# A change to a kernel

A Trainium2 kernel in raw Bass. Each change is traced through the code before it is run; then its result is given, and at the end why.

## The inputs

From the reference program:

~~~python
D_MODEL = 1024
BATCH = 1
SEQ = 1024
DEPTH = 1
CHUNK = 64
Q_BLOCK = 128
HEAD_DIM = D_MODEL // 16
N_HEADS_DIFF = D_MODEL // 256
N_HEADS_SB = D_MODEL // 128
DIFF_QK_WIDTH = N_HEADS_DIFF * 2 * HEAD_DIM
DIFF_V_WIDTH = N_HEADS_DIFF * 2 * HEAD_DIM
SB_WIDTH = N_HEADS_SB * HEAD_DIM
N_BRANCHES = 2
IN_WIDTH = 2 * DIFF_QK_WIDTH + DIFF_V_WIDTH + 3 * SB_WIDTH + N_BRANCHES * D_MODEL
D_FF = ((8 * D_MODEL // 3 + 255) // 256) * 256
CONV_WIDTH = 3
N_BUCKETS = 32
MAX_DISTANCE = 128
NORM_EPS = 1e-6
kernel_name = "hybrid_diff_stickbreak_convffn_block"
_drawn_inputs = setup_inputs
def setup_inputs(seed: int = 0) -> dict:
    key = jax.random.key(seed)
    ks = jax.random.split(key, 20)
    f32 = jnp.float32
    nrm = lambda k, shape, s: jax.random.normal(k, shape, f32) * s
    return {
        "x": nrm(ks[0], (BATCH, SEQ, D_MODEL), 1.0),
        "norm_mix_g": 1.0 + nrm(ks[1], (DEPTH, D_MODEL), 0.02),
        "w_in": nrm(ks[2], (DEPTH, D_MODEL, IN_WIDTH), D_MODEL ** -0.5),
        "diff_lambda_q1": nrm(ks[3], (DEPTH, HEAD_DIM), 0.1),
        "diff_lambda_k1": nrm(ks[4], (DEPTH, HEAD_DIM), 0.1),
        "diff_lambda_q2": nrm(ks[5], (DEPTH, HEAD_DIM), 0.1),
        "diff_lambda_k2": nrm(ks[6], (DEPTH, HEAD_DIM), 0.1),
        "diff_subln_g": 1.0 + nrm(ks[7], (DEPTH, 2 * HEAD_DIM), 0.02),
        "rel_bias": nrm(ks[8], (N_BUCKETS, N_HEADS_DIFF), 0.5),
        "w_branch_diff": nrm(ks[9], (DEPTH, DIFF_V_WIDTH, D_MODEL), DIFF_V_WIDTH ** -0.5),
        "w_branch_sb": nrm(ks[10], (DEPTH, SB_WIDTH, D_MODEL), SB_WIDTH ** -0.5),
        "w_out": nrm(ks[11], (DEPTH, D_MODEL, D_MODEL), D_MODEL ** -0.5),
        "norm_ffn_g": 1.0 + nrm(ks[12], (DEPTH, D_MODEL), 0.02),
        "w_ffn_up": nrm(ks[13], (DEPTH, D_MODEL, 2 * D_FF), D_MODEL ** -0.5),
        "ffn_conv_w": nrm(ks[14], (DEPTH, CONV_WIDTH, D_FF), CONV_WIDTH ** -0.5),
        "ffn_conv_b": nrm(ks[15], (DEPTH, D_FF), 0.02),
        "w_ffn_down": nrm(ks[16], (DEPTH, D_FF, D_MODEL), D_FF ** -0.5),
        "norm_final_g": 1.0 + nrm(ks[17], (D_MODEL,), 0.02),
    }
def setup_inputs(seed=0):
    import zlib
    import numpy as np
    out = dict(_drawn_inputs(seed))
    spreads = {}
    factors = {'norm_mix_g': 2.876,
     'diff_lambda_q1': 4.769,
     'diff_lambda_k1': 3.463,
     'diff_lambda_q2': 8.0,
     'diff_subln_g': 6.245,
     'norm_ffn_g': 4.03,
     'ffn_conv_b': 5.586,
     'norm_final_g': 2.871}
    for name, (base, spread) in spreads.items():
        noise = np.random.default_rng([zlib.crc32(name.encode()), seed]).standard_normal(out[name].shape)
        drawn = base * np.exp(spread * noise) if base else spread * noise
        out[name] = __import__('jax').numpy.asarray(drawn.astype(out[name].dtype))
    for name, factor in factors.items():
        out[name] = (out[name] * factor).astype(out[name].dtype)
    return out
~~~

## The kernel

This version passes the check below. Parts that the changes do not touch are left out, as marked.

~~~python
from contextlib import ExitStack
import numpy as np
import concourse.bass as bass
from concourse import mybir
P = 128
D = 1024
S = 1024
KT = D // P
HD = D // 16
NPAIR = 4
CHUNK = 64
QK_W = 512
# ... lines 13 to 21 left out
STRIP = 256
# ... lines 23 to 37 left out
def build(nc, t, out):
    ctx = ExitStack()
    scopes = [ctx]
    def sb(name, shape, dtype=f32):
        return scopes[-1].enter_context(nc.sbuf_tensor(name, shape, dtype))
    def sem(name):
        return ctx.enter_context(nc.semaphore(name))
# ... lines 45 to 49 left out
    with ctx:
        PS = ctx.enter_context(nc.psum_tensor("PS", [P, 8, 512], f32))
        ident = sb("ident", [P, P])
# ... lines 53 to 59 left out
        g_sub_s = sb("g_sub_s", [P, 1])
# ... lines 61 to 63 left out
        eps = sb("eps", [P, 1])
# ... lines 65 to 76 left out
        y_s = scratch("y_s", [2 * NPAIR, P, S])
        rel_s = scratch("rel_s", [NPAIR, P * TW])
        bias_s = scratch("bias_s", [NPAIR, P, TW])
        class Slots:
            def __init__(self, name):
                self.loaded = [sem(f"{name}_loaded{i}") for i in range(2)]
                self.hi = sem(f"{name}_hi")
                self.lo = sem(f"{name}_lo")
        def slot_load(w, par, src, split=None):
            if split is not None:
                nc.sync.wait_ge(w.hi, split)
# ... lines 88 to 90 left out
        def slot_hi(w, par, arrivals, used=None):
# ... lines 92 to 94 left out
            nc.scalar.activation(WS[:, par, 0, :], RAW[:, par, :], ACT.Copy).then_inc(w.hi, 1)
        def slot_lo(w, par, split):
            nc.gpsimd.wait_ge(w.hi, split)
            nc.gpsimd.tensor_tensor(WS[:, par, 1, :], RAW[:, par, :],
                                    WS[:, par, 0, :].bitcast(f32), ALU.subtract).then_inc(w.lo, 1)
        def raw3(par, parts=KT):
            return RAW[:, par, :].rearrange("p (k c) -> p k c", k=parts)
        def slot_view(par, parts=KT):
            return WS[:, par, :, :].rearrange("p h (k c) -> p h k c", k=parts)
# ... lines 104 to 109 left out
        def block_mm(ws, b, x, o, kts):
            for n, k in enumerate(kts):
                wk = [ws[:, i, k, b * P:(b + 1) * P] for i in range(2)]
                for half in range(2):
                    last = mm3(PS[:, o + half, :], wk,
                               [x[i][:, k, half * 512:half * 512 + 512] for i in range(2)],
                               n == 0, n == len(kts) - 1)
            return last
        class Norm:
            def __init__(self, name, gain, xn, dst, junk_bank, banks_):
                self.sq, self.rms, self.rs = sem(f"{name}_sq"), sem(f"{name}_rms"), sem(f"{name}_rs")
                self.xn_ready, self.tr = sem(f"{name}_xn"), sem(f"{name}_tr")
                self.hi, self.lo = sem(f"{name}_hi"), sem(f"{name}_lo")
                self.gain, self.xn, self.dst, self.junk, self.banks = gain, xn, dst, junk_bank, banks_
            def square(self, x, b):
                if b:
                    nc.scalar.wait_ge(self.sq, b)
                nc.scalar.activation(banks(self.junk), x, ACT.Square,
                                     accum_out=ssq[:, b:b + 1]).then_inc(self.sq, 1)
            def root(self, half):
                nc.scalar.wait_ge(self.sq, 4 * half + 4)
                nc.scalar.activation(rms[:, 4 * half:4 * half + 4], ssq[:, 4 * half:4 * half + 4],
                                     ACT.Sqrt, bias=eps[:, 0:1], scale=1.0 / D).then_inc(self.rms, 1)
            def scale(self, half, x):
                nc.vector.wait_ge(self.rms, half + 1)
                nc.vector.reciprocal(rstd[:, 4 * half:4 * half + 4],
                                     rms[:, 4 * half:4 * half + 4]).then_inc(self.rs, 1)
                nc.vector.wait_ge(self.rs, half + 1)
                for b in range(4):
                    r = 4 * half + b
                    nc.vector.tensor_scalar(self.xn(r), x(r), rstd[:, r:r + 1], None,
                                            ALU.mult).then_inc(self.xn_ready, 1)
            def transpose(self, half):
                nb = len(self.banks)
                for k in range(KT):
# ... lines 145 to 149 left out
                    for b in range(4):
                        last = nc.tensor.transpose(PS[:, self.banks[n % nb], b * P:(b + 1) * P],
                                                   self.xn(4 * half + b)[:, k * P:(k + 1) * P],
                                                   ident[:, :])
                    last.then_inc(self.tr, 1)
            def split_hi(self, half):
                for k in range(KT):
                    n = half * KT + k
                    nc.scalar.wait_ge(self.tr, n + 1)
                    nc.scalar.activation(self.dst[:, 0, k, half * 512:half * 512 + 512],
                                         PS[:, self.banks[n % len(self.banks)], :], ACT.Copy,
                                         scale=self.gain[:, k:k + 1]).then_inc(self.hi, 1)
            def split_lo(self, half):
                for k in range(KT):
                    n = half * KT + k
                    nc.vector.wait_ge(self.hi, n + 1)
                    nc.vector.scalar_tensor_tensor(
                        self.dst[:, 1, k, half * 512:half * 512 + 512],
# ... lines 168 to 176 stand in the diff
                RAW = sb("RAW", [P, 2, SLOT])
                w = Slots("w_in")
                w_in = t["w_in"][0].rearrange("(k p) c -> p k c", p=P)
                s_id = sem("st_identity")
                s_const = sem("st_const")
                s_mem = sem("st_masks")
                s_x = [sem(f"st_x{b}") for b in range(KT)]
                s_cd = sem("st_dve")
# ... lines 185 to 190 left out
                with Scope():
                    X1 = sb("X1", [P, KT, D])
                    rel_b = sb("rel_b", [NB, NPAIR])
                    onehot = sb("onehot", [NB, TW])
                    rel_w = sb("rel_w", [NB, NPAIR, P])
                    rel_rows = sb("rel_rows", [P, NPAIR, TW])
                    bias_tile = sb("bias_tile", [P, NPAIR, TW])
# ... lines 198 to 203 left out
                    with nc.Block() as block:
                        @block.sync
                        def _(sp):
                            for b in range(0, KT, 2):
                                sp.dma_start(X1[:, b, :], t["x"][0, b * P:(b + 1) * P, :]).then_inc(s_x[b], 16)
                            for ap, src in (
# ... lines 210 to 216 left out
                            ):
                                sp.dma_start(ap, src).then_inc(s_const, 16)
# ... lines 219 to 223 left out
                            for h in range(NPAIR):
# ... lines 225 to 230 left out
                        def _(act):
# ... lines 232 to 250 left out
                            nc.scalar.activation(suffix[:, :], suffix_f[:, :], ACT.Copy).then_inc(s_ca, 1)
                            nc.scalar.activation(prefix[:, :], suffix_f[:, :], ACT.Copy,
                                                 scale=-1.0, bias=1.0).then_inc(s_ca, 1)
                            nc.scalar.activation(ident_b[:, :], ident[:, :], ACT.Copy).then_inc(s_ca, 1)
                        @block.gpsimd
                        def _(pool):
                            pool.memset(ident[:, :], 0.0).then_inc(s_id, 1)
                            pool.memset(eps[:, :], EPS).then_inc(s_id, 1)
# ... lines 259 to 273 left out
                            pool.wait_ge(s_relld, 16 * NPAIR)
# ... lines 275 to 277 left out
                        def _(dve):
                            dve.wait_ge(s_relb, 32)
                            nc.vector.tensor_copy(rel_w[:, :, :], rel_b[:, :].rearrange("b (h a) -> b h a", a=1)
                                                  .to_broadcast((NB, NPAIR, P))).then_inc(s_cd, 1)
                            for h in range(NPAIR):
                                dve.wait_ge(s_relmm, h + 1)
                                nc.vector.tensor_scalar(rel_rows[:, h, :], PS[:, 2 + h % 4, 0:TW],
                                                        PS[:, 2 + h % 4, 0:1], None, ALU.subtract).then_inc(s_cd, 1)
# ... lines 286 to 289 left out
                            nc.vector.tensor_tensor(lam_p[:, :, :], lam_v[:, 0:4:2, :], lam_v[:, 1:4:2, :],
                                                    ALU.mult).then_inc(s_cd, 1)
                            dve.wait_ge(s_cd, 6)
                            nc.vector.tensor_reduce(lam_s[:, :], lam_p[:, :, :], AX.X, ALU.add).then_inc(s_cd, 1)
# ... lines 294 to 296 left out
                            nc.vector.tensor_scalar(g_sub_s[:, :], g_sub[:, :], 1.0 - LAMBDA_INIT, None,
                                                    ALU.mult).then_inc(s_cd, 1)
# ... lines 299 to 324 left out
                def stacks(flat):
                    at = [flat[:, i * 2 * S:(i + 1) * 2 * S] for i in range(4)]
                    return [a.rearrange("p (n s) -> p n s", n=2) for a in at[:3]] + [at[3]]
                d_stack = stacks(DS[:, :])
                VD = d_stack[3].rearrange("p (b h a d) -> p b h a d", b=KT, a=2, h=2)
# ... lines 330 to 345 left out
                with nc.Block() as block:
# ... lines 347 to 377 left out
                    def _(dve):
                        with dve.Fori(0, 2) as br:
                            for q in range(NQ):
                                par = q % 2
                                if q < 4:
                                    for b in range(2):
                                        dve.wait_ge(s_hi, br * EV + (2 * q + b + 1))
                                        at = b * 2 * S
# ... lines 386 to 396 left out
                    def _(pool):
                        def strips(br, last):
                            for q in range(NQ):
# ... lines 400 to 403 left out
                                src = stage[par].rearrange("p (b s) -> p b s", b=2).bitcast(f32)
# ... lines 405 to 415 left out
                    def _(pe):
                        with pe.Fori(0, 2) as br:
                            for q in range(NQ):
# ... lines 419 to 421 left out
                                if q < 4:
                                    for b in range(2):
                                        e = 2 * q + b
                                        pe.wait_ge(s_lo, br * EV + max(e - 1, 0))
                                        block_mm(ws, b, hx, 2 * b, range(KT)).then_inc(s_mm, 1)
                                else:
                                    for b in range(KT):
                                        pe.wait_ge(s_lo, br * EV + (8 + (q - 4) * KT + b - 1))
                                        for k in range(KT):
                                            last = mm3(PS[:, b % 4, 0:STRIP],
                                                       [hx[i][:, k, b * P:(b + 1) * P] for i in range(2)],
                                                       [ws[:, i, k, :] for i in range(2)], k == 0, k == KT - 1)
                                        last.then_inc(s_mm, 1)
# ... lines 435 to 440 left out
            d_st = [sem(f"at_d_stored{i}") for i in range(2)]
# ... lines 442 to 446 left out
            b_yt, b_y, b_st = sem("at_b_y_tmp"), sem("at_b_y"), sem("at_b_stored")
# ... lines 448 to 451 left out
            MR = sb("MR", [P, 6 * S], f32r)
            WG = sb("WG", [P, 2, 2, KT, P], f32r)
# ... lines 454 to 461 left out
            AT = MR[:, 0:4 * S].rearrange("p (h j q) -> p h j q", h=2, j=KT)
# ... lines 463 to 479 left out
            GB = 7
# ... lines 481 to 497 left out
            def b_loads(eng, i):
                qk_loads(eng, i, 12, 8, b_stack, b_ld)
                for half in range(2):
                    eng.dma_start(b_stack[3][:, half * S:(half + 1) * S].bitcast(f32),
                                  v_s[1, :, bass.ds(i, 1), half * S:(half + 1) * S].rearrange("p i s -> p (i s)")
                                  ).then_inc(b_ld, 16)
            def gate_cols(b, i=0):
                return w_in[:, :, bass.ds(i * (-NPAIR * P) + (t["w_in"].shape[2] - P - b * P), P)]
# ... lines 506 to 513 left out
            def y_rows(blk, a, b):
                return y_s[bass.ds(blk, 1), :, a:b].rearrange("i p s -> p (i s)")
            with nc.Block() as block:
                @block.sync
                def _(sp):
# ... lines 519 to 523 left out
                    def gate_steps(i, g):
                        if g - 1 in ends_at:
                            x = ends_at[g - 1]
                            sp.wait_ge(g_ev, i * NGH + (x + 1))
                            blk = i * -NPAIR + (15 - x // 2)
                            sp.dma_start(gate_s[bass.ds(blk, 1), :, (x % 2) * 512:(x % 2) * 512 + 512]
                                         .rearrange("a p s -> p (a s)"), GS[:, x % 2, :]).then_inc(g_st[x % 2], 16)
                            if x % 2:
                                b = x // 2 + 3
                                sp.wait_ge(g_lo, i * NPAIR + b)
                                sp.dma_start(RG[:, :, :], gate_cols(b, i)).then_inc(g_ld, 16)
                    def pair(i, more):
                        for g in range(ND):
                            gate_steps(i, g)
                            if g >= 4 and g % 2 == 0:
                                o = (g - 4) // 2
                                sp.wait_ge(d_oe, i * 4 + (o + 1))
# ... lines 541 to 546 stand in the diff
                                s = tiles[step - 3][0]
                                sp.wait_ge(b_y, i * 4 + (2 * s + 2))
                                sp.dma_start(y_rows(i + NPAIR, s * 512, (s + 1) * 512), YB[:, :]).then_inc(b_st, 16)
                        if more:
                            b_loads(sp, i + 1)
                    with sp.Fori(0, NPAIR - 1) as i:
# ... lines 553 to 559 stand in the diff
                @block.tensor
                def _(pe):
                    st, mh, ml, _ = d_stack
                    sst, smh, sml, _ = b_stack
                    def gates(i, g):
                        for x, k in units_at.get(g, []):
                            b, half = divmod(x, 2)
                            if k == 0:
                                pe.wait_ge(g_ev, i * NGH + x)
                                if half == 0:
                                    pe.wait_ge(g_lo, i * NPAIR + (b + 1))
                            last = mm3(PS[:, GB, :], [WG[:, b % 2, h, k, :] for h in range(2)],
                                       [hx[h][:, k, half * 512:half * 512 + 512] for h in range(2)],
                                       k == 0, k == KT - 1)
                            if k == KT - 1:
                                last.then_inc(g_mm, 1)
                    with pe.Fori(0, NPAIR) as i:
                        pe.wait_ge(d_ld, i * 176 + 176)
                        pe.wait_ge(b_y, i * 4)
                        for step in range(ND):
                            if step < NQB:
                                for n in range(2):
                                    if step:
                                        pe.wait_ge(d_ex, i * 16 + (2 * step + n - 1))
                                    for c in range(0, width(step), 512):
# ... lines 585 to 588 left out
                                        last = nc.tensor.matmul(score_view(n, c, e), q, ml[:, n, c:e],
                                                                start=False, stop=True)
                                    last.then_inc(d_sc, 1)
                            if step >= 4 and step % 2 == 0:
# ... lines 593 to 596 left out
                                for j in range(2 * g + 2):
                                    last = mm3(PS[:, 6, 0:G2], [VD[:, j, h].rearrange("p a d -> p (a d)")
                                                                for h in range(2)],
                                               [AT[:, h, j, :] for h in range(2)], j == 0, j == 2 * g + 1)
                                last.then_inc(d_o, 1)
                            if 2 <= step < NQB + 2:
                                qb = step - 2
                                pe.wait_ge(d_a, i * NQB + (qb + 1))
                                for x, js in enumerate(fulls[qb]):
# ... lines 606 to 608 left out
                                    for j in js:
                                        last = nc.tensor.transpose(
                                            PS[:, 4 + v % 2, (j - js[0]) * P:(j - js[0] + 1) * P],
                                            PR[:, qb % 2, 0, j * P:(j + 1) * P], ident[:, :])
                                    last.then_inc(d_tr, 1)
# ... lines 614 to 616 left out
                        for step in range(B0, NT + 2):
# ... lines 618 to 625 left out
                            if 0 <= step < NT:
# ... lines 627 to 631 left out
                                for h in range(2):
                                    last = nc.tensor.matmul(PS[:, 2 + a, c:], suffix[:, :],
# ... lines 634 to 636 left out
                                last.then_inc(b_ti, 1)
                            if 0 <= step + 4 < NT:
# ... lines 639 to 646 left out
                                last = nc.tensor.matmul(z, k, sml[:, a, s * 512 + c:(s + 1) * 512],
                                                        start=False, stop=True, skip_group_check=True)
                                r = j - 4 * s
                                if r >= 0:
                                    m = c if r == 3 else r * P
                                    e = (r + 1) * P
                                    last = nc.tensor.matmul(PS[:, a, m:e], ident_b[:, :],
                                                            neg_mask[:, 2 * P - (e - m):], start=False,
                                                            stop=True, skip_group_check=True)
                                last.then_inc(b_z, 1)
                            gates(i, ND + step - B0)
                            if step >= 2:
# ... lines 659 to 663 left out
                                for h in range(2):
                                    last = nc.tensor.matmul(
# ... lines 666 to 669 left out
                                last.then_inc(b_av, 1)
                def gate_split_hi(i, b):
                    nc.scalar.wait_ge(g_ld, i * (16 * NPAIR) + 16 * (b + 3))
                    nc.scalar.activation(WG[:, b % 2, 0], RG[:, :, :], ACT.Copy).then_inc(g_hi, 1)
                @block.scalar
                def _(act):
                    act.preload_act_table_set("natural_log_exp_and_others")
                    for n in range(2):
                        act.wait_ge(g_ld, 16 * (n + 1))
                        nc.scalar.activation(WG[:, n, 0], RG[:, :, :], ACT.Copy).then_inc(g_hi, 1)
                    def gates(i, g):
                        if g - 1 in ends_at:
                            x = ends_at[g - 1]
                            act.wait_ge(g_mm, i * NGH + (x + 1))
                            act.wait_ge(g_st[x % 2], i * (16 * NPAIR) + 16 * (x // 2))
                            nc.scalar.activation(GS[:, x % 2, :], PS[:, GB, :], ACT.Copy).then_inc(g_ev, 1)
                            if x % 2:
                                gate_split_hi(i, x // 2)
                    with act.Fori(0, NPAIR) as i:
                        for step in range(ND):
                            gates(i, step)
                            if step < NQB:
                                for n in range(2):
# ... lines 693 to 696 left out
                                    nc.scalar.activation(PR[:, step % 2, n, 0:width(step)],
                                                         score_view(n, 0, width(step)), ACT.Exp,
                                                         bias=nmax[:, u % 4:u % 4 + 1],
# ... lines 700 to 746 left out
                def _(dve):
                    with dve.Fori(0, NPAIR) as i:
                        for step in range(ND):
                            if step < NQB:
                                for n in range(2):
                                    u = 2 * step + n
                                    a, b, at = bias_window(step)
                                    dve.wait_ge(d_sc, i * 16 + (u + 1))
                                    nc.vector.tensor_tensor(score_view(n, a, b), score_view(n, a, b),
                                                            BT[:, at:at + b - a], ALU.add).then_inc(d_ba, 1)
# ... lines 757 to 760 left out
                            if 1 <= step < NQB + 1:
# ... lines 762 to 765 left out
                                nc.vector.reciprocal(rinv[:, u:u + 2], esum[:, u:u + 2]).then_inc(d_ri, 1)
                                dve.wait_ge(d_ri, i * NQB + (qb + 1))
                                nc.vector.tensor_scalar(rlam[:, qb % 2:qb % 2 + 1], rinv[:, u + 1:u + 2],
                                                        lam[:, 0:1], None, ALU.mult).then_inc(d_rl, 1)
                                dve.wait_ge(d_rl, i * NQB + (qb + 1))
                                nc.vector.tensor_scalar(p[:, 1], p[:, 1], rlam[:, qb % 2:qb % 2 + 1],
                                                        None, ALU.mult).then_inc(d_p1, 1)
                                dve.wait_ge(d_p1, i * NQB + (qb + 1))
                                nc.vector.scalar_tensor_tensor(p[:, 0], p[:, 0], rinv[:, u:u + 1], p[:, 1],
                                                               ALU.mult, ALU.subtract).then_inc(d_a, 1)
                            if 2 <= step < NQB + 2:
                                qb = step - 2
                                for x, js in enumerate(fulls[qb]):
                                    v = tr_before[qb] + x
                                    at = AT[:, :, js[0]:js[-1] + 1, (qb % 2) * P:(qb % 2 + 1) * P]
# ... lines 781 to 785 left out
                        for step in range(B0, B1):
                            if 0 <= step < NT:
# ... lines 788 to 792 left out
                                nc.vector.tensor_tensor(WF[:, step % 2, c:], ZC[:, step % 4, c:],
                                                        PS[:, 2 + a, c:], ALU.subtract).then_inc(b_ar, 1)
# ... lines 795 to 823 left out
                            if 0 <= step - 3 < NT and tiles[step - 3][1] == 0:
                                s, j, a = tiles[step - 3]
                                dve.wait_ge(b_yt, i * 4 + (2 * s + a + 1))
                                if a == 0:
                                    dve.wait_ge(b_st, i * 32 + 16 * s)
                                nc.vector.tensor_tensor(YB[64 * a:64 * a + 64, :],
                                                        PS[0:64, out_bank[s, a], :], YT[:, :],
                                                        ALU.add).then_inc(b_y, 1)
                @block.gpsimd
                def _(pool):
# ... lines 834 to 839 left out
                    with pool.Fori(0, NPAIR) as i:
                        for g in range(ND):
                            if g - 1 in ends_at and ends_at[g - 1] % 2:
                                b = ends_at[g - 1] // 2
                                gate_split_lo(b % 2, i * NPAIR + (b + 3))
                        for step in range(B0, NT + 4):
# ... lines 846 to 859 left out
                            if g - 1 in ends_at and ends_at[g - 1] % 2:
                                b = ends_at[g - 1] // 2
                                gate_split_lo(b % 2, i * NPAIR + (b + 3))
        with Scope():
            X = sb("X", [P, KT, D])
            YH = sb("YH", [P, 2, KT, S], f32r)
            WS = sb("WS_b", [P, 2, 2, SLOT], f32r)
            RAW = sb("RAW_b", [P, 2, SLOT])
            w = Slots("w_mg")
            wbd = t["w_branch_diff"][0].rearrange("(k p) c -> p k c", p=P)
            wbs = t["w_branch_sb"][0].rearrange("(k p) c -> p k c", p=P)
            w_out = t["w_out"][0].rearrange("(c b p) n -> p c b n", b=2, p=P)
            def branch_src(c, par):
                cols = slice(c * STRIP, (c + 1) * STRIP)
# ... lines 874 to 944 stand in the diff
            m_sg = sem("mg_sigmoid")
# ... lines 946 to 953 stand in the diff
            w_up = t["w_ffn_up"][0].rearrange("(k p) (z c) -> p k z c", p=P, z=2)
            w_dn = t["w_ffn_down"][0].rearrange("(c b p) n -> p c b n", b=2, p=P)
            raw4 = [RAW[:, i, :].rearrange("p (k z c) -> p k z c", k=KT, z=2) for i in range(2)]
            xn = GT[:, :, :, :].rearrange("p i z s -> p (i z) s")
            norm = Norm("ffn", g_ffn, lambda b: xn[:, b % 4, :], YH, 0, (2, 3, 4, 5, 6, 7))
            MC = D // STRIP
            def up_src(f, par):
                cols = bass.ds(f * P, P)
                return [(raw4[par][:, :, z, :], w_up[:, :, z, cols]) for z in range(2)]
            def down(ws, act_par, o, o_read, mm_sem, first=0, last_e=16):
                for e in range(first, last_e):
                    sblk, half = divmod(e, 2)
                    nc.tensor.wait_ge(o_read, o + max(e - 3, 0))
                    for b in range(2):
                        last = mm3(PS[:, 4 + e % 4, :],
                                   [MR[:, act_par, b, h, sblk * P:(sblk + 1) * P] for h in range(2)],
                                   [ws[:, h, b, half * 512:half * 512 + 512] for h in range(2)],
                                   b == 0, b == 1)
                    last.then_inc(mm_sem, 1)
            def down_add(o, mm_sem, add_sem, first=0, last_e=16):
                for e in range(first, last_e):
                    sblk, half = divmod(e, 2)
                    nc.vector.wait_ge(mm_sem, o + (e + 1))
                    xs = X[:, sblk, half * 512:half * 512 + 512]
                    nc.vector.tensor_tensor(xs, PS[:, 4 + e % 4, :], xs, ALU.add).then_inc(add_sem, 1)
            with nc.Block() as block:
                @block.sync
                def _(sp):
                    def gate_loads(B):
# ... lines 983 to 985 left out
                        sp.dma_start(GT[:, B % 2, :, :], gate_v[:, B]).then_inc(m_gl[B % 2], 16)
# ... lines 987 to 989 left out
                    for n, (src, c) in enumerate(slots):
                        slot_load(w, n % 2, src(c, n % 2), n + 1)
# ... lines 992 to 998 left out
                def _(act):
                    def sig(B):
                        act.wait_ge(m_gl[B % 2], 16 * (B // 2 + 1))
                        nc.scalar.activation(GT[:, B % 2, :, :], GT[:, B % 2, :, :], ACT.Sigmoid).then_inc(m_sg, 1)
                    def hi(B):
                        act.wait_ge(m_m, B + 1)
                        nc.scalar.activation(MR[:, B // 2 % 2, B % 2, 0, :], GT[:, B % 2, 0, :],
                                             ACT.Copy).then_inc(m_h, 1)
# ... lines 1007 to 1025 left out
                    for half in range(2):
# ... lines 1027 to 1029 left out
                        norm.root(half)
# ... lines 1031 to 1035 left out
                def _(pool):
                    def lo(B):
                        pool.wait_ge(m_h, B + 1)
                        nc.gpsimd.tensor_tensor(MR[:, B // 2 % 2, B % 2, 1, :], GT[:, B % 2, 0, :],
                                                MR[:, B // 2 % 2, B % 2, 0, :].bitcast(f32),
# ... lines 1041 to 1060 left out
                def _(dve):
                    dve.wait_ge(m_x, 16 * KT)
                    def gate(B):
                        dve.wait_ge(m_sg, B + 1)
                        dve.wait_ge(m_mm, B + 1)
                        g = GT[:, B % 2]
                        nc.vector.tensor_tensor(g[:, 0, :], banks(0), g[:, 0, :], ALU.mult).then_inc(m_g1, 1)
                        nc.vector.tensor_tensor(g[:, 1, :], banks(1), g[:, 1, :], ALU.mult).then_inc(m_g2, 1)
# ... lines 1069 to 1076 left out
                        down_add((c - 1) * 16, m_o, m_add, 8, 16)
                    down_add(3 * 16, m_o, m_add, 0, 8)
                    dve.wait_ge(m_l, 8)
                    norm.scale(0, lambda b: X[:, b, :])
                    down_add(3 * 16, m_o, m_add, 8, 16)
                    norm.split_lo(0)
                    norm.scale(1, lambda b: X[:, b, :])
                    norm.split_lo(1)
# ... lines 1085 to 1092 stand in the diff
                    branches(0, 1)
                    for c in range(1, MC):
                        pe.wait_ge(w.lo, 2 if c == 1 else 2 * c)
                        pe.wait_ge(m_g2, 2 * c)
                        branches(1, 0)
                        pe.wait_ge(w.lo, 2 * c + 1)
                        pe.wait_ge(m_l, 2 * c)
                        down(slot_view(0, 2), (c - 1) % 2, (c - 1) * 16, m_add, m_o, 0, 8)
                        pe.wait_ge(m_g2, 2 * c + 1)
                        branches(1, 1)
                        down(slot_view(0, 2), (c - 1) % 2, (c - 1) * 16, m_add, m_o, 8, 16)
                    pe.wait_ge(w.lo, 8)
                    pe.wait_ge(m_l, 8)
                    down(slot_view(1, 2), 1, 3 * 16, m_add, m_o)
# ... lines 1107 to 1114 left out
            cv = GT[:, :, :, :].rearrange("p i z s -> p (i z) s")
# ... lines 1116 to 1120 left out
            with nc.Block() as block:
# ... lines 1122 to 1125 left out
                def _(sp):
                    with sp.Fori(0, (NCH - 1) // 2) as i:
                        for x, src in enumerate((lambda p: up_src(i * 4 + 2, p), lambda p: dn_src2(i * 2, p),
                                                 lambda p: up_src(i * 4 + 3, p), lambda p: up_src(i * 4 + 4, p),
                                                 lambda p: dn_src2(i * 2 + 1, p), lambda p: up_src(i * 4 + 5, p))):
                            slot_load(w, x % 2, src(x % 2), i * 6 + (x + 1))
# ... lines 1132 to 1135 left out
                    for b in range(KT):
                        sp.wait_ge(o_y, b + 1)
                        sp.dma_start(out[0, b * P:(b + 1) * P, :], X[:, b, :]).then_inc(o_st, 16)
# ... lines 1139 to 1143 left out
                def _(act):
                    def block_act(f, fi, b, par):
                        act.wait_ge(f_a, f + 1)
                        cw = bass.ds(f, 1)
                        if True:
                            nc.scalar.activation(cv[:, fi % 4, :], banks(0), ACT.Identity,
                                                 scale=conv_w[:, 2, cw], bias=conv_b[:, cw]
# ... lines 1151 to 1153 left out
                    def block_hi(f, fi, b, par):
                        act.wait_ge(f_p, f + 1)
                        nc.scalar.activation(MR[:, par, b, 0, :], cv[:, fi % 4, :], ACT.Copy).then_inc(f_h, 1)
# ... lines 1157 to 1159 left out
                    with act.Fori(0, (NCH - 1) // 2) as i:
                        def hi(x):
                            slot_hi(w, x % 2, i * 96 + (32 * (x // 2) + 64), used_before(i, x))
# ... lines 1163 to 1180 left out
                    for b in range(KT):
# ... lines 1182 to 1187 left out
                        nc.scalar.activation(rms[:, b:b + 1], ssq[:, b:b + 1], ACT.Sqrt, bias=eps[:, 0:1],
                                             scale=1.0 / D).then_inc(o_rms, 1)
# ... lines 1190 to 1213 left out
                def _(dve):
                    def block_dve(f, fi):
                        c = cv[:, fi % 4, :]
                        dve.wait_ge(f_c0, f + 1)
                        nc.vector.scalar_tensor_tensor(c[:, 1:], banks(0)[:, :S - 1],
                                                       conv_w[:, 1, bass.ds(f, 1)], c[:, 1:],
                                                       ALU.mult, ALU.add).then_inc(f_c1, 1)
# ... lines 1221 to 1293 left out
~~~

## The check

Each version is built for the chip and then run in the instruction-level simulator with its race detector on. The run must end, and the outputs must be finite and agree with the reference within bounds. A version can fail by a data race, a semaphore race, a deadlock, NaN or inf, wrong values, a read of memory that it has not written, or a refusal by the build. The simulator fills memory that was never written with NaN and refuses most reads of bytes that still belong to an earlier tile.

## Change 1, to the kernel above

~~~diff
--- before.py
+++ after.py
@@ -168,9 +168,11 @@
                         PS[:, self.banks[n % len(self.banks)], :], self.gain[:, k:k + 1],
                         self.dst[:, 0, k, half * 512:half * 512 + 512].bitcast(f32),
                         ALU.mult, ALU.subtract).then_inc(self.lo, 1)
+        DS = sb("DS", [P, 8 * S], f32r)
+        Y = DS[:, :].bitcast(f32).rearrange("p (k s) -> p k s", k=KT)
+        y_early, y_last = sem("sl_y_early"), sem("sl_y_last")
         with Scope():
             HT = sb("HT", [P, 2, KT, S], f32r)
-            DS = sb("DS", [P, 8 * S], f32r)
             BT = sb("BT", [P, TW])
             with Scope():
                 WS = sb("WS", [P, 2, 2, SLOT], f32r)
@@ -541,6 +543,12 @@
                                 sp.dma_start(y_rows(i, o * G2, (o + 1) * G2), YD[:, o % 2, :]).then_inc(d_st[o % 2], 16)
                         if more:
                             diff_loads(sp, i + 1)
+                        else:
+                            for par in range(2):
+                                sp.wait_ge(d_st[par], 16 * 2 * NPAIR)
+                            sp.wait_ge(b_st, 16 * 2 * (NPAIR - 1))
+                            for k in range(KT - 1):
+                                sp.dma_start(Y[:, k, :], y_s[k]).then_inc(y_early, 16)
                         for step in range(B0, B1):
                             gate_steps(i, ND + step - B0)
                             if 0 <= step - 3 < NT and tiles[step - 3][1:] == (0, 1):
@@ -553,7 +561,6 @@
                         pair(i, True)
                     pair(NPAIR - 1, False)
                     for par in range(2):
-                        sp.wait_ge(d_st[par], 16 * 2 * NPAIR)
                         sp.wait_ge(g_st[par], 16 * 4 * NPAIR)
                     sp.wait_ge(b_st, 16 * 2 * NPAIR)
                     sp.wait_ge(g_ld, 16 * (4 * NPAIR + 3))
@@ -874,71 +881,129 @@
                 return [(raw3(par)[:, 0:4, :], wbd[:, :, cols]), (raw3(par)[:, 4:8, :], wbs[:, :, cols])]
             def out_src(c, par):
                 return [(raw3(par, 2)[:, b:b + 1, :], w_out[:, c, b:b + 1, :]) for b in range(2)]
-            m_y = [sem(f"sl_y{k}") for k in range(KT)]
-            m_sq, m_ss, m_rt = sem("sl_square"), sem("sl_sum"), sem("sl_sqrt")
-            m_rc, m_yn = sem("sl_recip"), sem("sl_normed")
-            m_on = sem("sl_ones")
+            m_on, m_sq, m_ss = sem("sl_ones"), sem("sl_square"), sem("sl_sum")
+            m_rt, m_rc, m_dg = sem("sl_sqrt"), sem("sl_recip"), sem("sl_diagonal")
+            m_bc, m_yn = sem("sl_broadcast"), sem("sl_normed")
             m_yh, m_yp, m_yv = sem("sl_y_hi"), sem("sl_y_lo_pool"), sem("sl_y_lo_dve")
             m_x = sem("mg_x")
-            ORDER = (4, 5, 6, 7, 0, 1, 2, 3)
+            GT = sb("GT", [P, 2, 2, S])
             with Scope():
-                Y = sb("Y", [P, KT, S])
-                SQ = sb("SQ", [P, 8, 512])
+                ORDER = (4, 5, 6, 0, 1, 7, 2, 3)
                 ones = sb("ones", [P, P])
-                units = [(h, c) for h in range(NPAIR) for c in range(2)]
+                root = sb("root", [P, NPAIR * KT])
+                scale = sb("scale", [P, NPAIR * KT])
+                SQ = X[:, 0:4, :]
+                DG = X[:, 4:6, :].rearrange("p r (c q) -> p r c q", c=KT)
+                YN = GT[:, :, :, :].rearrange("p i z s -> p (i z) s")
                 with nc.Block() as block:
                     @block.sync
                     def _(sp):
-                        for k in (0, 4, 1, 5, 2, 6, 3, 7):
-                            sp.dma_start(Y[:, k, :], y_s[k]).then_inc(m_y[k], 16)
+                        sp.dma_start(Y[:, 7, :], y_s[7]).then_inc(y_last, 16)
                         slot_load(w, 0, branch_src(0, 0))
                         slot_load(w, 1, branch_src(1, 1))
-                        for b in range(KT):
+                        def x_load(b):
                             sp.dma_start(X[:, b, :], t["x"][0, b * P:(b + 1) * P, :]).then_inc(m_x, 16)
+                        for b in (6, 7):
+                            x_load(b)
+                        sp.wait_ge(m_ss, NPAIR)
+                        for b in range(4):
+                            x_load(b)
+                        sp.wait_ge(m_bc, NPAIR)
+                        for b in (4, 5):
+                            x_load(b)
                     @block.scalar
                     def _(act):
-                        for h in range(NPAIR):
-                            act.wait_ge(m_y[h], 16)
-                            nc.scalar.activation(SQ[:, 2 * h:2 * h + 2, :].rearrange("p a s -> p (a s)"), Y[:, h, :],
-                                                 ACT.Square).then_inc(m_sq, 1)
-                        for n in range(8):
-                            act.wait_ge(m_ss, n + 1)
-                            nc.scalar.activation(SQ[:, n, :], PS[:, n, :], ACT.Sqrt, bias=eps[:, 0:1],
-                                                 scale=1.0 / P).then_inc(m_rt, 1)
-                        for k in ORDER:
+                        def square(h):
+                            if h == 0:
+                                act.wait_ge(y_early, 16 * (KT - 1))
+                            nc.scalar.activation(SQ[:, h, :], Y[:, h, :], ACT.Square).then_inc(m_sq, 1)
+                        def sqrt(h):
+                            act.wait_ge(m_ss, h + 1)
+                            nc.scalar.activation(root[:, h * KT:(h + 1) * KT], PS[:, h % 2, 0:KT],
+                                                 ACT.Sqrt, bias=eps[:, 0:1], scale=1.0 / P).then_inc(m_rt, 1)
+                        def hi(n):
+                            k = ORDER[n]
                             if k < 4:
                                 act.wait_ge(m_yn, 2 * k + 2)
-                            else:
-                                act.wait_ge(m_y[k], 16)
-                            nc.scalar.activation(YH[:, 0, k, :], Y[:, k, :], ACT.Copy).then_inc(m_yh, 1)
+                            elif k == 7:
+                                act.wait_ge(y_last, 16)
+                            src = YN[:, k, :] if k < 4 else Y[:, k, :]
+                            nc.scalar.activation(YH[:, 0, k, :], src, ACT.Copy).then_inc(m_yh, 1)
+                        square(0)
+                        square(1)
+                        sqrt(0)
+                        square(2)
+                        sqrt(1)
+                        square(3)
+                        sqrt(2)
+                        hi(0)
+                        sqrt(3)
+                        hi(1)
                         slot_hi(w, 0, 32)
+                        for n in range(2, KT):
+                            hi(n)
                     @block.tensor
                     def _(pe):
+                        def sums(h):
+                            pe.wait_ge(m_sq, h + 1)
+                            for c in range(KT):
+                                n = h * KT + c
+                                last = nc.tensor.matmul(PS[:, h % 2, c:c + 1], SQ[:, h, c * P:(c + 1) * P],
+                                                        ones[:, 0:1], start=True, stop=True)
+                            last.then_inc(m_ss, 1)
+                        def broadcast(h):
+                            pe.wait_ge(m_dg, KT * (h + 1))
+                            if h == 3:
+                                pe.wait_ge(m_yn, 2)
+                            for c in range(KT):
+                                last = nc.tensor.matmul(
+                                    PS[:, 2 + 2 * (h % 3) + c // 4, c % 4 * P:(c % 4 + 1) * P],
+                                    ones[:, :], DG[:, h % 2, c, :], start=True, stop=True)
+                            last.then_inc(m_bc, 1)
                         pe.wait_ge(m_on, 1)
-                        for n in range(8):
-                            pe.wait_ge(m_sq, n // 2 + 1)
-                            nc.tensor.matmul(PS[:, n, :], ones[:, :], SQ[:, n, :], start=True,
-                                             stop=True).then_inc(m_ss, 1)
+                        sums(0)
+                        sums(1)
+                        for h in range(NPAIR):
+                            broadcast(h)
+                            if h < 2:
+                                sums(h + 2)
                     def lo(eng, n, done):
                         k = ORDER[n]
                         eng.wait_ge(m_yh, n + 1)
-                        eng.tensor_tensor(YH[:, 1, k, :], Y[:, k, :], YH[:, 0, k, :].bitcast(f32),
+                        src = YN[:, k, :] if k < 4 else Y[:, k, :]
+                        eng.tensor_tensor(YH[:, 1, k, :], src, YH[:, 0, k, :].bitcast(f32),
                                           ALU.subtract).then_inc(done, 1)
                     @block.vector
                     def _(dve):
-                        for n, (h, c) in enumerate(units):
-                            dve.wait_ge(m_rt, n + 1)
-                            nc.vector.reciprocal(SQ[:, n, :], SQ[:, n, :]).then_inc(m_rc, 1)
-                            dve.wait_ge(m_rc, n + 1)
-                            y = Y[:, h, c * 512:(c + 1) * 512]
-                            nc.vector.scalar_tensor_tensor(y, y, g_sub_s[:, 0:1], SQ[:, n, :], ALU.mult,
-                                                           ALU.mult).then_inc(m_yn, 1)
-                        for n in (1, 3, 4, 5, 6, 7):
+                        def diagonals(h):
+                            at = slice(h * KT, (h + 1) * KT)
+                            dve.wait_ge(m_rt, h + 1)
+                            nc.vector.reciprocal(scale[:, at], root[:, at]).then_inc(m_rc, 1)
+                            dve.wait_ge(m_rc, h + 1)
+                            if h >= 2:
+                                dve.wait_ge(m_bc, h - 1)
+                            for c in range(KT):
+                                n = h * KT + c
+                                nc.vector.tensor_scalar(DG[:, h % 2, c, :], ident[:, :], scale[:, n:n + 1],
+                                                        None, ALU.mult).then_inc(m_dg, 1)
+                        def normed(h):
+                            dve.wait_ge(m_bc, h + 1)
+                            for c in range(2):
+                                at = slice(c * 512, (c + 1) * 512)
+                                nc.vector.scalar_tensor_tensor(
+                                    YN[:, h, at], Y[:, h, at], g_sub_s[:, 0:1],
+                                    PS[:, 2 + 2 * (h % 3) + c, :], ALU.mult, ALU.mult).then_inc(m_yn, 1)
+                        diagonals(0)
+                        for h in range(NPAIR):
+                            if h < 3:
+                                diagonals(h + 1)
+                            normed(h)
+                        for n in range(2, KT):
                             lo(nc.vector, n, m_yv)
                     @block.gpsimd
                     def _(pool):
                         pool.memset(ones[:, :], 1.0).then_inc(m_on, 1)
-                        for n in (0, 2):
+                        for n in range(2):
                             lo(nc.gpsimd, n, m_yp)
                         slot_lo(w, 0, 1)
             m_gl = [sem(f"mg_gates{i}") for i in range(2)]
@@ -946,8 +1011,7 @@
             m_mm, m_g1, m_g2, m_m = sem("mg_mm"), sem("mg_gated_d"), sem("mg_gated_b"), sem("mg_merged")
             m_h, m_l = sem("mg_hi"), sem("mg_lo")
             m_o, m_add = sem("mg_out"), sem("mg_added")
-            MR = sb("MR_b", [P, 2, 2, 2, S], f32r)
-            GT = sb("GT", [P, 2, 2, S])
+            MR = DS[:, :].rearrange("p (i b h s) -> p i b h s", i=2, b=2, h=2)
             gate_v = gate_s.rearrange("(z b) p s -> p b z s", z=2)
             yx = [YH[:, 0], YH[:, 1]]
             wf = Slots("w_ff")
@@ -1085,8 +1149,8 @@
                 @block.tensor
                 def _(pe):
                     def branches(par, b):
-                        block_mm(slot_view(par), b, yx, 0, range(4))
-                        block_mm(slot_view(par), b, yx, 2, range(4, 8)).then_inc(m_mm, 1)
+                        block_mm(slot_view(par), b, yx, 2, range(4, 8))
+                        block_mm(slot_view(par), b, yx, 0, range(4)).then_inc(m_mm, 1)
                     pe.wait_ge(w.lo, 1)
                     branches(0, 0)
                     pe.wait_ge(m_g2, 1)
~~~

### Trace

1. Hunks in order.
 - 168: `DS` (8·S f32r, 32 KiB per partition) moves out of the first `Scope`. `Y` is an f32 view of it [P,8,S]; `y_early` and `y_last` are new semaphores.
 - 541: in the last pair, sp waits on `d_st` and `b_st`, then loads `y_s[0..6]` into `Y`.
 - 553: the closing `d_st` wait goes away.
 - 874: the norm block is rewritten. `SQ` = X rows 0–3, `DG` = X rows 4–5, `YN` = `GT`; `root`, `scale` and `ones` are new; banks 0,1 hold sums and 2–7 broadcasts; `ORDER` is new.
 - 946: `MR` becomes a view of `DS`, and `GT` is allocated earlier.
 - 1085: the two `block_mm` calls in `branches` swap.

2. Space. The old norm scope held `Y` 32768 + `SQ` 16384 + `ones` 512 bytes. In its place stand `DS` 32768, `GT` 16384, `ones` 512, `root` 128 and `scale` 128, which is 256 bytes more. In the merge blocks `DS` takes the place of `MR_b`, both 32768 bytes. The first scope carries the same sum. The full total cannot be formed because allocations are left out; the growth is small. Semaphores: the eight `m_y` go, and `y_early`, `y_last`, `m_dg` and `m_bc` come, so the count falls.

3. Does anything still read `DS` when the early loads overwrite it? sp has passed `sp.wait_ge(d_oe, i * 4 + (o + 1))` for o = 0..3, and the new code also waits `d_st[par]` ≥ 16·2·4 = 128. Each pair makes four d stores, two per parity, so 4 pairs give 8·16 = 128. A store follows `d_oe`, which rests on `d_o`, raised by the last `VD` matmul. The Trainium skill states that matmuls start and complete in program order, so the score matmuls on `ml` are done as well. The other branch of the same `if`, `diff_loads(sp, i + 1)`, refills these stacks from the same point for earlier pairs, so the sand-path `sst` reads do not live in `DS`.

4. Are the DRAM rows complete? Rows 0–3 come from `y_rows(i, ...)` under `d_st`: four pieces of G2 = 256 columns, all landed at 128. Rows 4–6 come from `y_rows(i + NPAIR, ...)` in pairs 0–2, two stores each, 3·2·16 = 96, matching `16 * 2 * (NPAIR - 1)`. Pair 3's b stores come later on sp itself, so 96 cannot be reached with increments of theirs. Row 7 is read only in the next block, after `sp.wait_ge(b_st, 16 * 2 * NPAIR)`.

5. Can the stall on sp lock up? The stores that it waits for are already issued and need nothing more from sp. The `d_st` wait removed from the end is covered by the moved one, at the same value.

6. Arrival of `Y`. `square(0)` waits `y_early` ≥ 16·7 = 112, the full sum of seven loads, so no partial count passes. Later readers (dve `normed`, pool and dve `lo`) are ordered behind act through `m_sq`/`m_ss`/…/`m_bc` or `m_yh`. Row 7 has `act.wait_ge(y_last, 16)` before its `hi`.

7. Sums. `PS[:, h % 2, c:c + 1]` = SQ chunk transposed times `ones[:,0:1]`: K = 128 features, M = 128 tokens, N = 1. Token c·128+m lands on partition m, column c. Each matmul has start and stop both True and accumulates onto nothing, so clearing the bank's bits loses no data.

8. Bank reuse. sums(2) overwrites bank 0, read by sqrt(0). It follows broadcast(0), which waits `m_dg` ≥ 8; diagonals(0) waited `m_rt` ≥ 1. sums(3) and bank 1 go likewise through `m_dg` ≥ 16 and `m_rt` ≥ 2. sqrt(2) reads bank 0 while sums(3) writes bank 1, so no bank is shared by two engines.

9. Broadcast. `DG[k,c,q]` = ident[k,q]·scale[k,h·8+c]; `ones` transposed times it gives the scale of token c·128+q on every partition. Banks: h=0 → 2,3; h=1 → 4,5; h=2 → 6,7; h=3 → 2,3, behind `m_yn` ≥ 2, which is both halves of normed(0). `DG` slot reuse: diagonals(2) waits `m_bc` ≥ 1 and diagonals(3) waits ≥ 2, the broadcast that read that slot. `normed` has one PSUM input, legal for VectorE.

10. Is there a cycle of waits? PE runs sums0, sums1, bc0, sums2, bc1, sums3, bc2, bc3. DVE runs diag0, diag1, normed0, diag2, normed1, diag3, normed2, normed3. ACT runs sq0, sq1, rt0, sq2, rt1, sq3, rt2, hi0, rt3.
 - First: sq0, sums0, rt0, diag0, bc0.
 - Middle: sums2 needs sq2, which follows rt0; bc1 needs diag1 from rt1, which needs only sums1; rt2 needs sums2; diag2 needs rt2 and bc0.
 - Last: sums3 follows bc1 and needs sq3, ahead of rt2 on ACT; rt3 needs sums3; diag3 needs rt3 and bc1; bc3 needs 32 diagonals and normed0.
 Each need stands earlier, so the order completes.

11. DVE dependences on itself. `scale` is written by the reciprocal, then `dve.wait_ge(m_rc, h + 1)` precedes its use as a scalar. `YN` goes to ACT, whose hi for k < 4 waits `m_yn` ≥ 2k+2, then `lo` follows on `m_yh`.

12. ORDER = (4,5,6,0,1,7,2,3). ACT issues hi(0), hi(1), slot_hi, then hi(2..7). Pool takes lo 0,1 (rows 4,5) and DVE lo 2..7, waiting `m_yh` ≥ n+1. All eight rows of both halves of `YH` are covered. Pool's slot_lo needs `w.hi` ≥ 1, after two slot loads of 16 each reach 32; sp issues those before its `m_ss` wait.

13. X as scratch. Rows 6,7 load at once and overlap no scratch. Rows 0–3 load after `m_ss` ≥ 4, when every `SQ` reader has finished; rows 4,5 after `m_bc` ≥ 4, when every `DG` reader has. `m_x` still totals 8·16 = 128, which DVE waits for in the next block.

14. `GT` and `MR` in the merge block. Gate loads and `m_h` activations overwrite `YN` and `Y` after the norm block closes; its readers stand before that boundary on their own queues, and the `YH` products also cross it to PE. The MR split 2·2·2·1024 = 8192 = 8·S matches `DS`, and it is written as f32r by ACT and Pool.

15. `branches`: banks 2,3 take k 4–7 first, then banks 0,1 take k 0–3, and `m_mm` rises on the last. DVE reads both pairs only after `m_mm`. Rewriting waits on `m_g2`, incremented by the second DVE read; the first read stands ahead in VectorE's strict FIFO, so swapping the order opens nothing.

16. Weighing. No fault is met first in the printed lines. The riskiest new access is the early load into `DS` during the last pair; `sp.wait_ge(d_st[par], 16 * 2 * NPAIR)` closes it on the SBUF side, and together with the `b_st` wait on the DRAM side. The remaining doubt lies in the space total and the unseen readers of `DS`. The forecast is a pass.

Verdict before the run: it passes the check (chance of passing: 87 in 100).

### Result

The version passed the check.

## Why change 1 passed

A near version failed with a data race:

~~~text
PsumBankConflict: PSUM bank conflict (core 0): Activation READ(PS) and the earlier PE WRITE(PS) both use PSUM bank 0, partitions 0-31, and nothing orders them: the earlier instruction is PE instruction #3780 and engine Activation is only synchronized with PE instructions through #3772.
Prior Instruction I-4147 :  PE Matmult out=[dt.float32@PS_set+15:[[4096, 128], [1, 1]]] in=[dt.float32@ones_set:[[128, 128], [1, 1]], dt.float32@X_set+1920:[[8192, 128], [1, 128]]] start_tensor_calc=True stop_tensor_calc=True tile_size=(128, 128) tile_position=(0, 0)  update:S[sl_sum]++1
[cut]
~~~

From that version to this one:

~~~diff
--- before.py
+++ after.py
@@ -920,5 +920,5 @@
                         def sqrt(h):
                             act.wait_ge(m_ss, h + 1)
-                            nc.scalar.activation(root[:, h * KT:(h + 1) * KT], PS[:, 0, h * KT:(h + 1) * KT],
+                            nc.scalar.activation(root[:, h * KT:(h + 1) * KT], PS[:, h % 2, 0:KT],
                                                  ACT.Sqrt, bias=eps[:, 0:1], scale=1.0 / P).then_inc(m_rt, 1)
                         def hi(n):
@@ -949,5 +949,5 @@
                             for c in range(KT):
                                 n = h * KT + c
-                                last = nc.tensor.matmul(PS[:, 0, n:n + 1], SQ[:, h, c * P:(c + 1) * P],
+                                last = nc.tensor.matmul(PS[:, h % 2, c:c + 1], SQ[:, h, c * P:(c + 1) * P],
                                                         ones[:, 0:1], start=True, stop=True)
                             last.then_inc(m_ss, 1)
~~~

The new norm block could most easily have broken in bank 0. PE runs `sums(0)` and `sums(1)` back to back, and `sums(1)` waits only for `m_sq` ≥ 2. `sqrt(0)` waits only for `m_ss` ≥ 1. Nothing orders the read in `sqrt(0)` against the writes of `sums(1)`.

In the near version both use `PS[:, 0, ...]`. The message prints the PE write, which it calls the earlier instruction: the matmul writes `PS_set+15` from `X_set+1920`, which is h = 1, c = 7 (1024 + 896). It is PE instruction #3780, while Activation is synchronized only through #3772, eight earlier, the last of `sums(0)`. The Activation read is thus likely `sqrt(0)`; the message does not print its instruction.

Here `PS[:, h % 2, 0:KT]` and `PS[:, h % 2, c:c + 1]` put neighbouring h in different banks. Reuse after two steps is ordered: `sums(2)` follows `broadcast(0)`, whose `m_dg` ≥ 8 rests on `m_rt` ≥ 1; `sums(3)` follows `broadcast(1)`, whose `m_dg` ≥ 16 rests on `m_rt` ≥ 2.

The rule, in the message and in the Trainium skill's page on PSUM, is that two engines may not touch one bank and quadrant unordered, even at disjoint columns.

The trace in hindsight. The forecast was right. Step 8 decided it: it orders the reuse of banks 0 and 1 through `m_dg` and `m_rt` and sets `sqrt(2)` and `sums(3)` in different banks. It does not name the pair of the near version's run, `sqrt(0)` with `sums(1)`, nor `sqrt(1)` with `sums(2)`; the same parity closes both. One item of step 1 is false: it calls `ones` new, but `ones = sb("ones", [P, P])` is an unchanged line of the diff, and step 2 itself counts `ones` in the old scope; nothing else rests on it. Step 16 ranks the early load into `DS` as riskiest, while the near run broke at the sum bank. Steps 3 and 12 lean on left-out lines: the layout of `b_stack`, the setter of `d_oe`, the body of `slot_load`. The pass settles the doubts of step 16, space and unseen readers of `DS`, the latter for the simulator only; the chip was not run.

To carry over. When a change makes one engine produce small PSUM results in a pipeline that another engine reads, check by bank and quadrant, not by column, that the next write is either in another bank or quadrant, or ordered against the read (after it, where it overwrites what is read). For each reuse of a bank, follow the semaphore chain from the earlier read to the later write.
